# A change to a kernel

A Trainium2 kernel in raw Bass. Each change is traced through the code before it is run; then its result is given, and at the end why.

## The inputs

From the reference program:

~~~python
D_MODEL = 1024
BATCH = 1
SEQ = 256
DEPTH = 1
CTX_LEN = 256
GRID_W = 64
N_MIXERS = 2
EPS = 1e-6
N_MOD = 6
HG_EXPAND = 128
HG_HEADS = D_MODEL // HG_EXPAND
HG_DV = D_MODEL // HG_HEADS
HG_CHUNK = 64
N_HG_PROJ = 5
POOL_WINDOWS = (2, 4, 8, 16)
POOL_GROUPS = len(POOL_WINDOWS)
POOL_GDIM = D_MODEL // POOL_GROUPS
N_EXPERTS = 16
N_EXPERT_GROUPS = 4
EXPERTS_PER_GROUP = N_EXPERTS // N_EXPERT_GROUPS
TOP_K = 2
D_EXPERT = 256
DEPTH_2 = 4
CHUNK = 64
N_MIXERS_2 = 3
N_RET = (DEPTH_2 + 2) // 3
N_CONV = (DEPTH_2 + 1) // 3
N_SB = DEPTH_2 // 3
RET_HEADS = 4
RET_DK = D_MODEL // RET_HEADS
RET_DV = 2 * D_MODEL // RET_HEADS
ROPE_BASE = 10000.0
CONV_WIDTH = 31
SB_HEADS = 16
SB_DH = D_MODEL // SB_HEADS
SB_BLOCK = 128
D_FF = 4 * D_MODEL
_drawn_inputs = setup_inputs
def setup_inputs(seed=0):
    out = dict(first_inputs(seed))
    for name, value in second_inputs(seed + 1).items():
        if name != "x":
            out[name + "_2"] = value
    return out
def setup_inputs(seed=0):
    import zlib
    import numpy as np
    out = dict(_drawn_inputs(seed))
    spreads = {}
    factors = {'ctx': 3.501,
     'c_ctx': 4.236,
     'hg_lb_fwd': 2.786,
     'hg_lb_bwd': 2.729,
     'ret_q_norm_2': 3.88,
     'ret_k_norm_2': 3.925,
     'ret_gn_w_2': 4.004,
     'ret_gn_b_2': 7.964,
     'conv_pw1_b_2': 8.0,
     'conv_dw_b_2': 5.817,
     'conv_ln_w_2': 5.491,
     'conv_ln_b_2': 8.0,
     'conv_pw2_b_2': 7.091,
     'sb_q_norm_2': 8.0,
     'sb_k_norm_2': 26.847,
     'final_norm_2': 8.208}
    for name, (base, spread) in spreads.items():
        noise = np.random.default_rng([zlib.crc32(name.encode()), seed]).standard_normal(out[name].shape)
        drawn = base * np.exp(spread * noise) if base else spread * noise
        out[name] = __import__('jax').numpy.asarray(drawn.astype(out[name].dtype))
    for name, factor in factors.items():
        out[name] = (out[name] * factor).astype(out[name].dtype)
    return out
~~~

## The kernel

This version passes the check below. Parts that the changes do not touch are left out, as marked.

~~~python
from contextlib import ExitStack
import concourse.bass as bass
from concourse import mybir
F32 = mybir.dt.float32
F32R = mybir.dt.float32r
I32 = mybir.dt.int32
ALU = mybir.AluOpType
ACT = mybir.ActivationFunctionType
AX = mybir.AxisListType.X
MUL, ADD, SUB = ALU.mult, ALU.add, ALU.subtract
# ... lines 11 to 16 stand in the diff
C_END = 1792
C_RET, C_COS, C_SIN, C_SB, C_LT, C_MOE = 1792, 3328, 3584, 3840, 4224, 4240
C_ALL = 5016
# ... lines 20 to 42 left out
    def at(self, *event):
        return self.sem, self.table[event] if self.counted else 1
    def last(self):
        return self.sem, self.n
class Landed:
# ... lines 48 to 52 left out
    def all(self, n):
        return self.sem, 16 * n
class Banks:
# ... lines 56 to 58 left out
    def hold(self, pe, bank, *use):
        for name, value in self.freed.get(self.now.get(bank), ()):
            pe.wait_ge(self.signals[name].sem, value)
        self.now[bank] = use
        self.place[use] = bank
        return bank
# ... lines 65 to 68 left out
    def of(self, *use):
        return self.place.get(use, 0)
    def free(self, use, *signals):
        self.freed[use] = [(s.name, s.n) for s in signals]
RING, SIDE = (4, 5, 6, 7), (1, 2, 3)
# ... lines 74 to 153 left out
def build(nc, I, out, table):
    with ExitStack() as ctx:
        sem = lambda n: ctx.enter_context(nc.semaphore(n))
        sb = lambda n, s, d=F32: ctx.enter_context(nc.sbuf_tensor(n, s, d))
# ... lines 158 to 162 left out
        prj, trn, mm = signal("pe_project"), signal("pe_transpose"), signal("pe_product")
        whi_, ahi, aps, act = signal("act_weight_hi"), signal("act_hi"), signal("act_evacuate"), signal("act_other")
        wlv, vlo, vps, xr, vec = (signal("dve_weight_lo"), signal("dve_lo"), signal("dve_evacuate"),
# ... lines 166 to 171 left out
        xin, consts = (Landed(sem(n)) for n in ("x_landed", "consts_landed"))
# ... lines 173 to 177 left out
        banks = Banks(signals, table.setdefault("place", {}), table.setdefault("freed", {}))
        bank = [ctx.enter_context(nc.psum_tensor(f"bank{i}", [128, 512], F32)) for i in range(8)]
        X = [sb(f"X{i}", [128, D])[:, :] for i in range(2)]
# ... lines 181 to 185 left out
        CST = sb("CST", [128, C_END])
        PRM = sb("PRM", [128, 548])
        SM = sb("SM", [128, 256])
# ... lines 189 to 192 left out
        RWB = sb("RWB", [128, 144])
        ar = lambda o, n: ARENA[:, o:o + n]
        ident, ones = CST[:, C_ID:C_ID + 128], CST[:, C_ONE:C_ONE + 128]
        quads = CST[:, C_SEL:C_SEL + 32]
# ... lines 197 to 214 left out
        col, pt, at = {}, [], 0
# ... lines 216 to 226 left out
        HX, HC = [h[:, :, 0:256] for h in H16], [h[:, :, 256:512] for h in H16]
# ... lines 228 to 232 left out
        FT, FTC = eight(ar(2048, 2048)), eight(ar(4096, 2048))
# ... lines 234 to 236 left out
        MODT = SM[:, 80:144].rearrange("p (v t) -> p v t", t=16)
        slot = {0: 0, 1: 1, 3: 2, 4: 3}
        MRS = [G1B[:, 0:512], G2B[:, 512:1024]]
        MS = SM[:, 224:256]
        CSR = G2B[:, 0:256]
        sh1 = MODT[:, 0, :].rearrange("p (t v) -> p v t", v=2)
        sh2 = MODT[:, 2, :].rearrange("p (t v) -> p v t", v=2)[:, 0, :]
# ... lines 244 to 264 left out
        PG = [ar(4352 + 640 * i, 640) for i in range(2)]
        PT = [YH[:, 1024 + 256 * b:1280 + 256 * b] for b in range(4)] + [YL[:, 1024:1280]]
        PLACES = ((4,), (0, 1), (2, 3))
        FTB = ar(2048, 1024)
# ... lines 269 to 273 left out
        sg, sel, rk, wts = z(0, 32), z(32, 32), z(64, 32), z(96, 32)
        cc1, cc2 = z(128, 128), z(256, 128)
        gs, gr, gx, cnt, tot = z(384, 8), z(392, 8), z(400, 8), z(408, 8), z(424, 4)
# ... lines 277 to 283 stand in the diff
        def y_of(b, h):
            if h == 0:
                return YB0
# ... lines 287 to 289 left out
        HW = H16[0]
        HF = [HW[:, :, 0:256], HW[:, :, 256:512]]
# ... lines 292 to 296 left out
        RQK = [ar(2048 * s, 2048).rearrange("p (h m n) -> p h m n", h=4, m=2) for s in range(2)]
# ... lines 298 to 304 left out
        QG = [two(ar(11008, 512)), two(ar(13056, 512))]
# ... lines 306 to 339 left out
        INTO = {stage: HF if stage[0] == "ffn" else H8 for stage in CLOSE}
        gain_of = lambda stage, k: prm(GAIN[stage][0], GAIN[stage][1] + k)
        low_ready = lambda stage, q: (plo if q % 2 and stage not in CLOSE else vlo).at("n", stage, q)
        def load_rows(queue, k, landed):
            r, dst = 0, pt[k][0]
            for what, n in PARAMS[k]:
                ap = I[what]
                if what == "conv_dw_w_2":
                    src = ap.rearrange("o w (t p) -> (o w t) p", p=128)[124 * (k - 4):124 * (k - 3), :]
                    queue.dma_start(dst[r:r + n, :], src).then_inc(*landed())
                elif what in ("sb_q_norm_2", "sb_k_norm_2"):
                    queue.dma_start(dst[r:r + 1, 0:64], ap).then_inc(*landed())
                    queue.dma_start(dst[r:r + 1, 64:128], ap).then_inc(*landed())
                elif len(ap.shape) == 1:
                    queue.dma_start(dst[r:r + n, :], ap.rearrange("(t p) -> t p", p=128)).then_inc(*landed())
# ... lines 355 to 358 left out
        def sync_program(sp):
            state, moe = {}, base["moe"]
            def load(i):
                if i >= len(items):
                    return
                src, nk, nn = items[i]
# ... lines 365 to 367 left out
                if moe + 47 <= i < moe + 60 and i != moe + 49:
                    src = src(state["group"])
                if held[i] is not None:
                    sp.wait_ge(*wlow(held[i]))
                elif i < NR:
                    sp.wait_ge(*prj.at("mod_rows", MOD_FIRST[i // 2]))
# ... lines 374 to 382 left out
            def load_mod(n):
# ... lines 384 to 394 left out
                src = I["w_mod"][0][512 * half:512 * half + 512, 512 * c:512 * c + 512]
# ... lines 396 to 466 left out
        def tensor_program(pe):
            state = {"next": 0, "late": 0}
            def take():
                i = state["next"]
                state["next"] += 1
                nk = items[i][1]
                pe.wait_ge(*wlow(i))
                return i, [w[i % NS][:, :].rearrange("p (k n) -> p k n", k=nk) for w in (whi, wlo)]
# ... lines 475 to 478 left out
            def proj_b(use, acts=None, n=256, ready=None, group=RING, between=None):
                a = acts or H8
                bs = [banks.next(pe, group, "b", use, m) for m in range(n // 256)]
                i, w = take()
                if ready in CLOSE:
                    for q in range(4):
# ... lines 485 to 493 left out
                        pe.wait_ge(*vlo.at("n", ready, q))
                        for k in (2 * q, 2 * q + 1):
                            for m in range(2):
                                ps, c = bank[bs[0]][:, 256 * m:256 * m + 256], slice(128 * m, 128 * m + 128)
                                x = pe.matmul(ps, w[0][:, k, c], a[1][:, k, 0:n], start=False, stop=k == 7,
                                              skip_group_check=True)
# ... lines 500 to 514 left out
            def proj_w(use, ready=None):
                bs = [banks.next(pe, RING, "b", use, m) for m in range(2)]
                i, w = take()
                for k in range(8):
                    if ready is not None and k % 2 == 0:
                        if k == 2 and ready in CLOSE:
                            turned(ready, 1)
# ... lines 522 to 534 stand in the diff
            def proj_a(stage, acts, k0, begin, end):
                i, w = take()
                for h in range(2):
                    for m in range(2):
                        q = 2 * m + h
                        if begin:
                            banks.hold(pe, q, "acc", stage, q)
# ... lines 542 to 555 left out
            def columns(k, last=None):
                b = banks.next(pe, RING, "columns", k)
                for g in range(k, (last or k) + 1):
                    src, n, off = pt[g]
                    x = pe.transpose(bank[b][:, off - pt[k][2]:off - pt[k][2] + n], src[0:n, :], ident[0:n, 0:n])
                x.then_inc(*trn("columns", last or k))
            def rms_rows(stage):
                banks.hold(pe, 0, "rms", stage)
                pe.wait_ge(*vec.at("rstd", stage))
                for i in range(2):
                    x = pe.matmul(bank[0][:, 128 * i:128 * i + 128], ST[:, 8 + i:9 + i].to_broadcast([128, 128]), ident,
                                  start=True, stop=True)
                x.then_inc(*mm("rms", stage))
            def turned(stage, half):
                before = PREVIOUS[stage]
                for q in (2 * half, 2 * half + 1):
# ... lines 572 to 582 left out
                    x.then_inc(*trn("norm", stage, q))
            def norm(stage, xs, before=None, late=False, apart=()):
                for q in range(4):
                    if before is not None:
                        pe.wait_ge(*xr.at("x", before, q // 2))
                        pe.wait_ge(*xr.at("x", before, 2 + q // 2))
                    if q < len(apart):
                        b = banks.hold(pe, apart[q], "norm", stage, q)
                    else:
                        b = banks.next(pe, RING, "norm", stage, q)
                    for m in range(2):
                        for i in range(2):
                            k = 2 * q + m
                            x = pe.transpose(bank[b][:, 256 * m + 128 * i:256 * m + 128 * i + 128],
                                             xs[i][:, 128 * k:128 * k + 128], ident)
                    x.then_inc(*trn("norm", stage, q))
                if not late:
                    rms_rows(stage)
            def mod_rows(j):
                c = MOD_FIRST[j]
                b = banks.next(pe, SIDE, "mod_rows", c)
                if j == 0:
                    pe.wait_ge(*act.at("silu"))
                for k in range(8):
                    if k % 4 == 0:
                        pe.wait_ge(s_modf[2 * j + k // 4], 16)
                    w, t = MFIRST[2 * j + k // 4][:, 512 * (k % 4):512 * (k % 4) + 512], 32 * (k % 4)
                    x = pe.matmul(bank[b][t:t + 32, :], CSR[:, 32 * k:32 * k + 32], w, start=k < 4,
                                  stop=k >= 4)
                x.then_inc(*prj("mod_rows", c))
            def mod_cols(j):
                c = MOD_FIRST[j]
                b = banks.next(pe, SIDE, "mod_cols", c)
                pe.wait_ge(*act.at("mod_rows", c))
# ... lines 617 to 630 left out
            def warm(count):
                b = banks.next(pe, RING, "warm", count)
                pe.wait_ge(*vec.at("zeros"))
                for _ in range(count):
                    x = pe.matmul(bank[b][:, 0:256], HXX[:, 0:128], HXX[:, 0:256], start=True, stop=True)
                x.then_inc(*mm("warm", count))
                banks.free(("warm", count), mm)
            def unit_scores(u):
# ... lines 639 to 648 left out
                for h in range(2):
                    b = banks.hold(pe, 2 + h, "kdt", u, h)
                    for i in range(4):
                        src = (kd2[:, h, 0:128], kd2[:, h, 128:256], tmp[:, h, 256:384], tmp[:, h, 384:512])[i]
                        x = pe.transpose(bank[b][:, 128 * i:128 * i + 128], src, ident)
                    x.then_inc(*trn("kdt", u, h))
            def unit_state(u):
# ... lines 656 to 659 left out
                bs = [banks.hold(pe, 1 + h, "state", u, h) for h in range(2)]
# ... lines 661 to 713 left out
            def shifts():
                b = banks.next(pe, RING, "shifts")
                pe.wait_ge(*router.all(3))
                pe.wait_ge(*vps.at("mod_cols", 7))
                for k in range(8):
                    x = pe.matmul(bank[b][:, 0:16], sh2[:, k:k + 1].to_broadcast([128, 128]), rw[:, k, :], start=k == 0,
                                  stop=k == 7)
                x.then_inc(*mm("shifts"))
            def hgrn():
                warm(5)
                pe.wait_ge(*first.all(3))
                columns(0)
                warm(3)
                mod_rows(0)
# ... lines 728 to 742 stand in the diff
                    if j == 0:
                        pe.wait_ge(*cin.all(2))
                        norm("hg_c", XC, late=True, apart=SIDE)
                        rms_rows("hg_c")
                    if j == 1:
                        pe.wait_ge(*rows.all(17))
                        columns(2, 5)
                pe.wait_ge(*vlo.at("n", "hg_c", 3))
                for c in range(2):
                    for half in range(2):
# ... lines 753 to 762 left out
                        pe.wait_ge(*consts.all(1))
# ... lines 764 to 790 left out
                for j in range(4):
                    pe.wait_ge(*vlo.at("hg_y", j))
                    proj_a("hg", Y8, 2 * j, j == 0, j == 3)
                    if j == 0:
                        spread(2)
                        sums(3)
# ... lines 797 to 802 stand in the diff
                        bk = (0, 2)[c - 10]
                        if k == 0:
                            banks.hold(pe, bk, "mod_rows", c)
# ... lines 806 to 808 left out
                        x = pe.matmul(bank[bk][t:t + 32, :], cs[:, k, 0:1].to_broadcast([128, 32]), w, start=k < 4,
# ... lines 810 to 813 left out
                def mod_spread(c):
                    banks.hold(pe, 3, "mod_cols", c)
                    pe.wait_ge(*act.at("mod_rows", c))
                    rows = (G1B[:, 512:1024], G1B[:, 0:512])[c - 10]
                    pe.matmul(bank[3][:, :], quads[:, 0:1].to_broadcast([128, 128]), rows, start=True, stop=True).then_inc(
                        *trn("mod_cols", c))
                def gathered(b, piece, bk):
                    if b == 1:
                        pe.wait_ge(*vec.at("places", 1))
                    banks.hold(pe, bk, "gather", b, piece)
                    for k in range(4 * piece, 4 * piece + 4):
                        c = slice(128 * k, 128 * k + 128)
                        for i in range(2):
                            p = PG[i][:, 128 * b:128 * b + 128]
# ... lines 828 to 833 stand in the diff
                        for i in range(2):
                            x = pe.transpose(bank[3][:, 256 * (b % 2) + 128 * i:256 * (b % 2) + 128 * i + 128],
                                             PL[i][:, 128 * b:128 * b + 128], ident)
# ... lines 837 to 845 left out
                def hidden(n, half):
# ... lines 847 to 849 left out
                    if n % 4 == 0:
                        pe.wait_ge(*vlo.at("h", b, half))
# ... lines 852 to 858 left out
                def turn(n):
                    bk = 1 if n < 19 else 6
# ... lines 861 to 865 left out
                def down(n):
                    b, j = divmod(n, 4)
                    pe.wait_ge(*vlo.at("moe_at", n))
# ... lines 869 to 883 left out
                def scatter(b, h):
# ... lines 885 to 888 left out
                    for part in range(2):
                        if part:
                            pe.wait_ge(*vlo.at("moe_y", b, h))
# ... lines 892 to 901 left out
                for q in range(4):
# ... lines 903 to 905 left out
                    for m in range(2):
                        for i in range(2):
                            k = 2 * q + m
                            x = pe.transpose(bank[b][:, 256 * m + 128 * i:256 * m + 128 * i + 128],
                                             X[i][:, 128 * k:128 * k + 128], ident)
                    x.then_inc(*trn("norm", "moe", q))
                    if q == 1:
                        mod_late(4)
                banks.hold(pe, 7, "router")
                pe.wait_ge(*vec.at("rws"))
# ... lines 916 to 929 stand in the diff
                g = [gr[:, 4 * i:4 * i + 4] for i in range(2)]
                pe.matmul(bank[3][:, 0:4], UT, g[0], start=True, stop=True)
                pe.matmul(bank[3][:, 4:8], ones, g[0], start=True, stop=False)
# ... lines 933 to 941 stand in the diff
                for n in range(21):
                    b = n // 4
                    if n < 20:
# ... lines 945 to 965 left out
            def ffn(i):
                st = ("ffn", i)
                for j in range(17):
                    if j < 16:
                        proj_w((st, j), ready=st if j == 0 else None)
                    if j:
                        pe.wait_ge(*vlo.at(st, "y", j - 1))
                        proj_a(st, Y8, 2 * ((j - 1) % 4), j == 1, j == 16)
                        prj.also("y_free", st, j - 1)
            def ret(i):
# ... lines 976 to 996 left out
                for h in range(5):
# ... lines 998 to 1019 left out
                    if h:
                        pe.wait_ge(*vlo.at(st, h - 1, 0))
# ... lines 1022 to 1037 left out
            def conv():
# ... lines 1039 to 1044 left out
                bs = banks.next(pe, RING, "ln_sum")
# ... lines 1046 to 1180 left out
        def scalar_program(ac):
            state = {"next": 0}
            def split(i):
                if i >= len(items):
                    return
                ac.wait_ge(s_ld[place[i]], 16 * had[i])
                if i >= NS:
                    ac.wait_ge(*prj.at("item", i - NS))
                ac.copy(whi[i % NS][:, :], raw[place[i]][:, :]).then_inc(*whi_("w", i))
            def take(count=1):
                for _ in range(count):
                    state["next"] += 1
                    split(state["next"] + NS - 2)
# ... lines 1194 to 1200 left out
            def rstd(stage):
                ac.wait_ge(*vec.at("mean2", stage))
                ac.activation(ST[:, 12:14], ST[:, 10:12], ACT.Sqrt, bias=eps, scale=1.0 / D).then_inc(*act("rms", stage))
            def norm(stage, dst, shifted=False, late=False, ft=FT):
                if not late:
                    rstd(stage)
                for q in range(4):
                    ac.wait_ge(*(vec if shifted else vps).at("ft", stage, q))
                    ac.copy(dst[0][:, 2 * q:2 * q + 2, :], ft[:, 2 * q:2 * q + 2, :]).then_inc(*ahi("n", stage, q))
# ... lines 1210 to 1214 left out
            def seam(stage):
# ... lines 1216 to 1218 left out
                def high_part(q):
                    b = banks.of("norm", then, q)
                    ac.wait_ge(*trn.at("norm", then, q))
# ... lines 1222 to 1264 left out
            def hgrn():
# ... lines 1266 to 1275 left out
                def mod_out(j):
                    c = MOD_FIRST[j]
                    ac.wait_ge(*prj.at("mod_rows", c))
                    if j >= 2:
                        ac.wait_ge(*trn.at("mod_cols", MOD_FIRST[j - 2]))
                    b = banks.of("mod_rows", c)
                    ac.copy(MRS[j % 2], bank[b][:, :]).then_inc(*act("mod_rows", c))
                    banks.free(("mod_rows", c), act)
                def normed(q):
                    ac.wait_ge(*vec.at("ft", "hg_x", q))
                    ac.copy(HX[0][:, 2 * q:2 * q + 2, :], FT[:, 2 * q:2 * q + 2, :]).then_inc(*ahi("n", "hg_x", q))
                for d in range(2):
# ... lines 1288 to 1306 stand in the diff
                split(2)
                for j in range(4):
                    take()
                    if j == 0:
                        norm("hg_c", HC, shifted=True, late=True, ft=FTC)
# ... lines 1312 to 1315 left out
                for c in range(2):
# ... lines 1317 to 1319 left out
                    for m in (1, 3):
                        ac.copy(VT[:, m, 512 * c:512 * c + 512], bank[m][:, :]).then_inc(*aps("v", c, m))
# ... lines 1322 to 1341 left out
                def high(p):
                    s = slice(2 * p, 2 * p + 2)
                    ac.wait_ge(*vec.at("hg_y", p))
                    ac.copy(Y8[0][:, s, :], QO[:, s, :]).then_inc(*ahi("hg_y", p))
                for u in range(8):
                    ac.wait_ge(*trn.at("kdt", u, 0))
                    b = banks.of("kdt", u, 0)
                    ac.copy(KDT[:, 0, :, :], bank[b][:, :]).then_inc(*aps("kdt", u))
# ... lines 1350 to 1378 left out
            def moe():
                def mod_rows(c):
                    ac.wait_ge(*mm.at("mod_late", c, 1))
                    ac.copy((G1B[:, 512:1024], G1B[:, 0:512])[c - 10], bank[(0, 2)[c - 10]][:, :]).then_inc(
# ... lines 1383 to 1399 stand in the diff
                    ac.wait_ge(*prj.at("moe_y", b, h))
                    if b and h == 0:
                        ac.wait_ge(*mm.at("scatter", b - 1, 0))
                    if b == 4 and h:
                        ac.wait_ge(*mm.at("scatter", 0, 1))
                    ac.copy(y_of(b, h)[0], bank[4 + h][:, :]).then_inc(*ahi("moe_y", b, h))
# ... lines 1406 to 1409 left out
                def rows_out(q):
                    b = banks.of("norm", "moe", q)
                    ac.wait_ge(*trn.at("norm", "moe", q))
                    ac.copy(FT[:, 2 * q:2 * q + 2, :], bank[b][:, :]).then_inc(*aps("ft", "moe", q))
                    banks.free(("norm", "moe", q), aps)
                square(0)
                square(2)
                rows_out(0)
                rows_out(1)
# ... lines 1419 to 1432 stand in the diff
                    b = n // 4
                    if 0 < n < 20:
                        take()
                    if n:
                        bk = banks.of("moe_turn", n - 1)
# ... lines 1438 to 1440 left out
                        ac.copy(AT_[(n - 1) % 2][0], bank[bk][:, 0:256]).then_inc(*ahi("moe_at", n - 1))
# ... lines 1442 to 1450 left out
                    if n in (1, 4, 5):
                        r = (1, 4, 5).index(n)
                        ac.wait_ge(*trn.at("places", r))
                        for y in PLACES[r]:
                            ac.copy(PT[y], bank[3][:, 256 * (y % 2):256 * (y % 2) + 256]).then_inc(*aps("places", r))
# ... lines 1456 to 1473 left out
            def ffn(i):
                st = ("ffn", i)
                for j in range(17):
                    if j < 16:
# ... lines 1478 to 1481 left out
                        for m in range(2):
                            b = banks.of("b", (st, j), m)
                            ac.copy(TL[j % 2][:, m, :], bank[b][:, 256:512]).then_inc(*aps("low", st, j))
# ... lines 1485 to 1487 left out
                        ac.copy(yslot(j)[0], TU[j % 2]).then_inc(*ahi(st, "y", j))
# ... lines 1489 to 1693 left out
        def vector_program(ve):
            state = {"next": 0}
            def split(i):
                if i < len(items):
                    ve.wait_ge(*whi_.at("w", i))
                    ve.tensor_tensor(wlo[i % NS][:, :], raw[place[i]][:, :], f32(whi[i % NS][:, :]), SUB).then_inc(
                        *wlv("w", i))
            def take(count=1):
                for _ in range(count):
                    state["next"] += 1
                    split(state["next"] + NS - 2)
            def own(ins):
                ins.then_inc(*vec())
                ve.wait_ge(*vec.last())
# ... lines 1708 to 1713 left out
            def rstd(stage, before, at=0):
                ve.wait_ge(*act.at("x2", before, at + 3))
                p = ST[:, at:at + 4].rearrange("p (i h) -> p i h", h=2)
                ve.tensor_tensor(ST[:, 10:12], p[:, :, 0], p[:, :, 1], ADD).then_inc(*vec("mean2", stage))
                ve.wait_ge(*act.at("rms", stage))
                ve.reciprocal(ST[:, 8:10], ST[:, 12:14]).then_inc(*vec("rstd", stage))
                if stage == ("ret", 0):
                    ve.wait_ge(*vec.last())
                    ve.tensor_tensor(ST[:, 8:10], ST[:, 8:10], R1[:, 0:2], MUL).then_inc(*vec())
                    ve.tensor_tensor(ST[:, 12:14], ST[:, 12:14], R1[:, 2:4], MUL).then_inc(*vec("rstd", stage))
            def rows_of(stage):
                ve.wait_ge(*mm.at("rms", stage))
                ve.tensor_copy(RBC[:, :], bank[0][:, 0:256]).then_inc(*vps("rms", stage))
                banks.free(("rms", stage), vps)
                ve.wait_ge(*vps.last())
            def rms_rows(stage, before, at=0):
                rstd(stage, before, at)
                rows_of(stage)
            def norm(stage, scale, shift, dst, before, at=0, late=False):
                if not late:
                    rms_rows(stage, before, at)
                def low_part(q):
                    kk = slice(2 * q, 2 * q + 2)
                    ve.wait_ge(*ahi.at("n", stage, q))
                    ve.tensor_tensor(dst[1][:, kk, :], FT[:, kk, :], f32(dst[0][:, kk, :]), SUB).then_inc(
                        *vlo("n", stage, q))
                for q in range(4):
                    b = banks.of("norm", stage, q)
                    ve.wait_ge(*trn.at("norm", stage, q))
                    for m in range(2):
                        k = 2 * q + m
                        src, sc = bank[b][:, 256 * m:256 * m + 256], scale[:, k:k + 1]
                        if late:
                            x = ve.tensor_scalar(FT[:, k, :], src, sc, None, MUL)
                        else:
                            x = ve.scalar_tensor_tensor(FT[:, k, :], src, sc, RBC[:, :], MUL, MUL)
                        if m == 1 or shift is not None:
                            x.then_inc(*vps("ft", stage, q))
                    banks.free(("norm", stage, q), vps)
                    if shift is not None:
                        ve.wait_ge(*vps.last())
                        for m in range(2):
                            k = 2 * q + m
                            ve.tensor_scalar(FT[:, k, :], FT[:, k, :], shift[:, k:k + 1], None, ADD).then_inc(
                                *vec("ft", stage, q))
                    if q in (1, 3):
                        low_part(q - 1)
# ... lines 1761 to 1779 left out
            def seam(stage, factor=None):
                then = NEXT[stage]
                def low_part(q):
                    b, dst = banks.of("norm", then, q), INTO[then]
# ... lines 1784 to 1874 left out
            def unit_state(u):
                d = u % 2
                order = [0, 1, 2] if d == 0 else [3, 2, 1]
                bs = [banks.of("state", u, n) for n in range(3)]
# ... lines 1879 to 1881 left out
                for h in range(2):
                    ve.tensor_copy(SA[:, h, 0, :], bank[bs[h]][:, 0:128]).then_inc(*vec())
# ... lines 1884 to 1892 left out
            def hgrn():
# ... lines 1894 to 1912 left out
                def normalized(v):
                    stage, ft = (("hg_x", FT), ("hg_c", FTC))[v]
                    for q in range(4):
                        b = banks.of("norm", stage, q)
                        ve.wait_ge(*trn.at("norm", stage, q))
# ... lines 1918 to 1920 left out
                def modulated(v, q):
                    stage, ft = (("hg_x", FT), ("hg_c", FTC))[v]
                    ve.wait_ge(*vps.at("hat", stage, q))
                    for k in (2 * q, 2 * q + 1):
                        ve.tensor_scalar(ft[:, k, :], ft[:, k, :], MS[:, 8 * v + k:8 * v + k + 1], sh1[:, v, k:k + 1], MUL,
                                         ADD).then_inc(*vec("ft", stage, q))
                def low_part(v, q):
                    stage, ft, dst = (("hg_x", FT, HX), ("hg_c", FTC, HC))[v]
                    kk = slice(2 * q, 2 * q + 2)
                    ve.wait_ge(*ahi.at("n", stage, q))
                    ve.tensor_tensor(dst[1][:, kk, :], ft[:, kk, :], f32(dst[0][:, kk, :]), SUB).then_inc(
# ... lines 1932 to 1939 left out
                for d, name in enumerate(("hg_lb_fwd", "hg_lb_bwd")):
# ... lines 1941 to 1943 left out
                    ve.tensor_tensor(e0, a0, mx, SUB).then_inc(*vec())
                    ve.tensor_tensor(e1, a1, mx, SUB).then_inc(*vec("lb_max", d))
                    ve.wait_ge(*act.at("lb", d))
                    own(ve.tensor_tensor(mx, e0, e1, ADD))
# ... lines 1948 to 1970 stand in the diff
                normalized(1)
                for q in range(4):
                    modulated(1, q)
# ... lines 1974 to 1992 left out
                ve.wait_ge(*consts.all(1))
# ... lines 1994 to 2022 left out
                def scaled(p):
# ... lines 2024 to 2029 left out
                    ve.tensor_tensor(Y8[1][:, y, :], QO[:, y, :], f32(Y8[0][:, y, :]), SUB).then_inc(*vlo("hg_y", p))
# ... lines 2031 to 2068 left out
                add_gated("hg", G1B)
            def rank(dst, v, n, tie, c1, c2):
                g = v.shape[1]
# ... lines 2072 to 2082 stand in the diff
                    hh, hl = HT[b % 2]
                    ve.wait_ge(*ahi.at("h", b, piece))
                    ve.tensor_tensor(hl[:, 4 * piece:4 * piece + 4, :], FTB[:, o:o + 512].rearrange("p (k n) -> p k n", k=4),
                                     f32(hh[:, 4 * piece:4 * piece + 4, :]), SUB).then_inc(*vlo("h", b, piece))
                def outputs(b, h):
                    y = y_of(b, h)
                    ve.wait_ge(*ahi.at("moe_y", b, h))
                    ve.tensor_tensor(y[1], bank[4 + h][:, :], f32(y[0]), SUB).then_inc(*vlo("moe_y", b, h))
                    banks.free(("moe_y", b, h), vlo)
                def rows_out(q):
                    b = banks.of("norm", "moe", q)
                    ve.wait_ge(*trn.at("norm", "moe", q))
                    ve.tensor_copy(FT[:, 2 * q:2 * q + 2, :], two(bank[b][:, :])).then_inc(*vps("ft", "moe", q))
                    banks.free(("norm", "moe", q), vps)
# ... lines 2097 to 2103 stand in the diff
                    ve.scalar_tensor_tensor(sg[:, 16 * i:16 * i + 16], bank[7][:, 256 + 16 * i:272 + 16 * i],
                                            ST[:, 8 + i:9 + i], SHL, MUL, ADD).then_inc(*vec("logits"))
                banks.free(("router",), vec)
                ve.wait_ge(*router.all(4))
                halves = lambda ap: ap.rearrange("p (i e) -> p i e", i=2)
                quads = lambda ap: ap.rearrange("p (g e) -> p g e", e=4)
                c1, c2 = (t.rearrange("p (g i j) -> p g i j", g=8, i=4) for t in (cc1, cc2))
# ... lines 2111 to 2116 left out
                own(ve.tensor_reduce(gs, quads(sel), AX, ADD))
                rank(quads(gr), quads(gs), 4, LT, c1[:, 0:2], c2[:, 0:2])
                own(ve.tensor_scalar(gr, gr, 0.5, None, ALU.is_lt))
                vec.also("groups")
                own(ve.tensor_tensor(quads(rk), quads(rk), gr.rearrange("p (g e) -> p g e", e=1).to_broadcast([128, 8, 4]),
                                     MUL))
                own(ve.tensor_tensor(gx, gr, GROW, MUL))
                own(ve.tensor_reduce(base_, quads(gx), AX, ADD))
                own(ve.tensor_scalar(away, base_, -1.0, 384.0, MUL, ADD))
# ... lines 2126 to 2134 stand in the diff
                    ve.tensor_scalar(PG[i][:, 0:128], IOTA[:, 0:128], spot[:, i:i + 1], ST[:, 8 + i:9 + i], ALU.is_equal,
                                     MUL).then_inc(*vec("places", 0))
                own(ve.tensor_tensor(wts, rk, sg, MUL))
                own(ve.tensor_reduce(den, halves(wts), AX, ADD))
# ... lines 2139 to 2141 left out
                own(ve.tensor_reduce(quads(cwt), wts.rearrange("p (i g j) -> p i j g", i=2, g=4), AX, ADD))
                for i in range(2):
                    ve.tensor_scalar(PL[i], IOTA, spot[:, i:i + 1], None, ALU.is_equal).then_inc(*vec())
                own(ve.tensor_scalar(tot[0:1, :], bank[3][0:1, 8:12], 128.5, None, ALU.is_ge))
                own(ve.tensor_tensor(tot[0:1, :], tot[0:1, :], GROW[0:1, 0:4], MUL))
# ... lines 2147 to 2160 stand in the diff
                ve.wait_ge(*mm.at("weights"))
# ... lines 2162 to 2168 stand in the diff
                        mod_cols(n + 2)
                    if 0 < n < 20:
                        take()
                    if n:
                        bk = banks.of("moe_turn", n - 1)
                        ah, al = AT_[(n - 1) % 2]
                        ve.wait_ge(*ahi.at("moe_at", n - 1))
                        ve.tensor_tensor(al, bank[bk][:, 0:256].rearrange("p (k n) -> p k n", k=2), f32(ah), SUB).then_inc(
                            *vlo("moe_at", n - 1))
# ... lines 2178 to 2209 left out
                ve.wait_ge(*fgl.all(1))
# ... lines 2211 to 2215 left out
            def ffn(i):
                st = ("ffn", i)
                for j in range(16):
# ... lines 2219 to 2224 left out
                    ve.wait_ge(*aps.at("low", st, j))
# ... lines 2226 to 2232 left out
                    ve.tensor_tensor(yslot(j)[1], th, f32(yslot(j)[0]), SUB).then_inc(*vlo(st, "y", j))
# ... lines 2234 to 2242 left out
            def ret(i):
                st = ("ret", i)
                ve.wait_ge(*retc[i].all(1))
                def rotate(h8):
                    g, dst = QG[h8 % 2], RQK[h8 // 4][:, h8 % 4, :, :]
# ... lines 2248 to 2250 left out
                    ve.tensor_tensor(dst[:, 0, :], m1[:, 0, :], m2[:, 1, :], SUB).then_inc(*vec())
# ... lines 2252 to 2389 left out
            def stick():
# ... lines 2391 to 2446 left out
                def low(q):
                    b = banks.of("sb_y", q)
                    ve.wait_ge(*ahi.at("sb_y", q))
                    y = slice(2 * q, 2 * q + 2)
                    ve.tensor_tensor(Y8[1][:, y, :], two(bank[b][:, :]), f32(Y8[0][:, y, :]), SUB).then_inc(*vlo("sb_y", q))
                    banks.free(("sb_y", q), vlo)
# ... lines 2453 to 2496 left out
            ve.wait_ge(*finl.all(1))
            for i in range(2):
                ve.scalar_tensor_tensor(XN[i], X[i][:, :], ST[:, 8 + i:9 + i], FN, MUL, MUL).then_inc(*vec("final", i))
        def pool_program(po):
            def norm(stage, dst, ft=FT):
                for q in (1, 3):
                    kk = slice(2 * q, 2 * q + 2)
                    po.wait_ge(*ahi.at("n", stage, q))
                    po.tensor_tensor(dst[1][:, kk, :], ft[:, kk, :], f32(dst[0][:, kk, :]), SUB).then_inc(
                        *plo("n", stage, q))
# ... lines 2507 to 2521 left out
def constants():
# ... lines 2523 to 2542 left out
    f = np.float32(10000.0) ** (-np.arange(128, dtype=np.float32) / np.float32(128))
    ang = (np.arange(256, dtype=np.float32)[None, :] * f[:, None].astype(np.float32)).astype(np.float64)
    c[:, C_COS:C_COS + 256] = np.cos(ang)
    c[:, C_SIN:C_SIN + 256] = np.sin(ang)
    diag = np.where(p[None, :] < p[:, None], 0.0, NEG)
    c[:, C_SB:C_SB + 128] = diag
    c[:, C_SB + 256:C_SB + 384] = diag
# ... lines 2550 to 2556 stand in the diff
    import concourse.bacc as _bacc
    from concourse import mybir as _mybir
    from concourse.bass_utils import run_bass_kernel_spmd as _run
    table, arrays = {}, {}
    for _ in range(2):
# ... lines 2562 to 2571 left out
~~~

## The check

Each version is built for the chip and then run in the instruction-level simulator with its race detector on. The run must end, and the outputs must be finite and agree with the reference within bounds. A version can fail by a data race, a semaphore race, a deadlock, NaN or inf, wrong values, a read of memory that it has not written, or a refusal by the build. The simulator fills memory that was never written with NaN and refuses most reads of bytes that still belong to an earlier tile. The race detector takes semaphore waits and drains, with what follows from them, as order. Queue order serves between TensorE's matmuls and transposes, except in the row-tile case below; on another engine it does not order a compute instruction's write after an earlier compute instruction's read, whatever the distance. It also counts as data races, when nothing orders them, two engines on one PSUM bank and 32-partition quadrant, reads included; two matmuls from different row tiles of one tiling mode into one bank and quadrant; and two Pool instructions in which different Q7 cores both read or both write the same 16 partitions, the cores being counted from each operand's start partition. A wait on an engine's compute instruction covers its earlier compute instructions. Most reads of SBUF or PSUM bytes last written under another tensor's name are refused, padding included.

## Change 1, to the kernel above

~~~diff
--- before.py
+++ after.py
@@ -11,6 +11,7 @@
 D = 1024
 EPS = 1e-6
 NEG = -1e30
+LEAST = 1.1754944e-38
 NR, NS = 3, 4
 C_ID, C_SEL, C_BLK, C_ONE, C_MF, C_MB, C_RF, C_RB = 0, 128, 256, 384, 512, 640, 768, 1280
 C_FIRST = 160
@@ -277,7 +278,7 @@
         den, rank_, over, spot, base_, away = (z(432 + 2 * k, 2) for k in range(6))
         CW, cwt = SM[:, 18:38], SM[:, 38:46]
         rw = RW.rearrange("p (k e) -> p k e", k=8)
-        LGT = ar(9600, 256)[0:16, :]
+        LGT = ar(9600, 256)
         AG = [ar(9472 + 512 * i, 256) for i in range(2)]
         AU = [ar(9472 + 512 * i + 256, 256) for i in range(2)]
         AT_ = [[t[:, 256 * i:256 * i + 256].rearrange("p (k n) -> p k n", k=2) for t in (YH, YL)] for i in range(2)]
@@ -522,13 +523,12 @@
                         pe.wait_ge(*low_ready(ready, k // 2))
                     for m in range(2):
                         c = slice(128 * m, 128 * m + 128)
-                        if k:
-                            pe.matmul(bank[bs[m]][:, 0:256], w[1][:, k, c], HW[:, k, 0:256], start=False, stop=False,
-                                      skip_group_check=True)
-                        x = pe.matmul(bank[bs[m]][:, :], w[0][:, k, c], HW[:, k, :], start=k == 0, stop=k == 7,
-                                      skip_group_check=True)
-                        if not k:
-                            pe.matmul(bank[bs[m]][:, 0:256], w[1][:, k, c], HW[:, k, 0:256], start=False, stop=False,
+                        pe.matmul(bank[bs[m]][:, :], w[0][:, k, c], HW[:, k, :], start=k == 0, stop=False,
+                                  skip_group_check=True)
+                for m in range(2):
+                    for k in range(8):
+                        c = slice(128 * m, 128 * m + 128)
+                        x = pe.matmul(bank[bs[m]][:, 0:256], w[1][:, k, c], HW[:, k, 0:256], start=False, stop=k == 7,
                                       skip_group_check=True)
                 x.then_inc(*prj("item", i))
                 prj.also("b", use)
@@ -728,15 +728,14 @@
                 pe.wait_ge(*early.all(6))
                 columns(1)
                 mod_rows(1)
+                pe.wait_ge(*xin.all(2))
+                norm("hg_x", X, late=True)
+                rms_rows("hg_x")
                 mod_cols(0)
                 mod_cols(1)
-                pe.wait_ge(*xin.all(2))
-                norm("hg_x", X, late=True)
                 mod_rows(2)
-                rms_rows("hg_x")
+                mod_rows(3)
                 mod_cols(2)
-                warm(4)
-                mod_rows(3)
                 mod_cols(3)
                 for j in range(4):
                     proj_b(("q", j), H16, 256, "hg_x" if j == 0 else None)
@@ -797,6 +796,12 @@
                     if j == 1:
                         spread(3)
             def moe():
+                def fill(at, count):
+                    banks.hold(pe, 5, "fill", at)
+                    for _ in range(count):
+                        x = pe.matmul(bank[5][:, 0:128], ident, ident, start=True, stop=True)
+                    x.then_inc(*mm("fill", at))
+                    banks.free(("fill", at), mm)
                 def mod_late(count):
                     for n in range(state["late"], state["late"] + count):
                         c, k = 10 + n // 8, n % 8
@@ -828,6 +833,15 @@
                             o = bank[bk][:, 128 * (k % 4):128 * (k % 4) + 128]
                             x = pe.matmul(o, X[i][:, c], p, start=i == 0, stop=i == 1)
                     x.then_inc(*mm("gather", b, piece))
+                def first_gathered(piece):
+                    for e in range(2):
+                        b = banks.hold(pe, ((4, 5), (7, 1))[piece][e], "gather", 0, piece, e)
+                        for m in range(2):
+                            k = 4 * piece + 2 * e + m
+                            for i in range(2):
+                                x = pe.matmul(bank[b][:, 128 * m:128 * m + 128], X[i][:, 128 * k:128 * k + 128],
+                                              PG[i][:, 0:128], start=i == 0, stop=i == 1)
+                        x.then_inc(*mm("gather", 0, piece, e))
                 def places(r):
                     banks.hold(pe, 3, "places", r)
                     for b in PLACES[r]:
@@ -916,14 +930,17 @@
                 for k in range(8):
                     if k % 2 == 0:
                         pe.wait_ge(*(aps if k < 4 else vps).at("ft", "moe", k // 2))
-                    x = pe.matmul(bank[7][0:16, 0:256], rw[:, k, :], FT[:, k, :], start=k == 0, stop=k == 7)
+                    t = 32 * (k % 4)
+                    x = pe.matmul(bank[7][t:t + 32, 0:256], RWB[:, 16 * k:16 * k + 32], FT[:, k, :], start=k < 4, stop=k >= 4)
                 x.then_inc(*mm("router"))
                 mod_late(4)
                 pe.wait_ge(*aps.at("logits"))
                 for i in range(2):
-                    x = pe.transpose(bank[7][:, 256 + 16 * i:272 + 16 * i], LGT[:, 128 * i:128 * i + 128], ident[0:16, 0:16])
+                    x = pe.matmul(bank[7][:, 256 + 16 * i:272 + 16 * i], LGT[:, 128 * i:128 * i + 128], quads[:, 0:16],
+                                  start=True, stop=True)
                 x.then_inc(*trn("logits"))
                 mod_late(8)
+                fill(0, 14)
                 banks.hold(pe, 3, "counts")
                 pe.wait_ge(*router.all(4))
                 pe.wait_ge(*vec.at("groups"))
@@ -933,9 +950,10 @@
                 pe.matmul(bank[3][:, 4:8], UT, g[1], start=False, stop=True)
                 pe.matmul(bank[3][:, 8:12], ones, g[0], start=True, stop=False)
                 pe.matmul(bank[3][:, 8:12], ones, g[1], start=False, stop=True).then_inc(*mm("counts"))
+                fill(1, 9)
                 pe.wait_ge(*vec.at("places", 0))
-                gathered(0, 0, 4)
-                gathered(0, 1, 5)
+                first_gathered(0)
+                first_gathered(1)
                 pe.wait_ge(*vec.at("chosen"))
                 banks.hold(pe, 3, "weights")
                 weights_of(0, 0).then_inc(*mm("weights"))
@@ -1288,19 +1306,19 @@
                     ac.wait_ge(*vec.at("lb_max", d))
                     ac.activation(SM[:, 58:74], SM[:, 58:74], ACT.Exp).then_inc(*act("lb", d))
                 mod_out(0)
-                mod_out(1)
                 ac.wait_ge(*mm.at("warm", 3))
                 ac.wait_ge(*xin.all(2))
                 sum_squares(X, "hg_x")
                 rstd("hg_x")
-                mod_out(2)
+                mod_out(1)
                 normed(0)
                 normed(1)
+                mod_out(2)
+                split(0)
+                split(1)
                 mod_out(3)
-                split(0)
                 normed(2)
                 normed(3)
-                split(1)
                 ac.wait_ge(*cin.all(2))
                 sum_squares(XC, "hg_c", 4)
                 rstd("hg_c")
@@ -1383,17 +1401,21 @@
                         *act("mod_rows", c))
                     banks.free(("mod_rows", c), act)
                 def modulated(b, piece):
-                    bk = banks.of("gather", b, piece)
-                    ac.wait_ge(*mm.at("gather", b, piece))
+                    bk = banks.of("gather", b, piece) if b else banks.of("gather", 0, piece, 0)
                     if b:
+                        ac.wait_ge(*mm.at("gather", b, piece))
                         ac.wait_ge(*vlo.at("h", b - 1, piece))
-                    for k in range(4 * piece, 4 * piece + 4):
+                    else:
+                        ac.wait_ge(*mm.at("gather", 0, piece, 0))
+                    for k in range(4 * piece, 4 * piece + (4 if b else 2)):
                         o = 128 * (k % 4)
                         ac.activation(FTB[:, 128 * k:128 * k + 128], bank[bk][:, o:o + 128], ACT.Identity,
                                       scale=MS[:, 16 + k:17 + k], bias=sh2[:, k:k + 1]).then_inc(*act("ftb", b, piece))
-                    banks.free(("gather", b, piece), act)
+                    banks.free(("gather", b, piece) if b else ("gather", 0, piece, 0), act)
                 def high(b, piece):
-                    ac.wait_ge(*(vec if b == 0 and piece else act).at("ftb", b, piece))
+                    ac.wait_ge(*act.at("ftb", b, piece))
+                    if b == 0:
+                        ac.wait_ge(*vec.at("ftb", 0, piece))
                     o = 512 * piece
                     ac.copy(HT[b % 2][0][:, 4 * piece:4 * piece + 4, :], FTB[:, o:o + 512]).then_inc(*ahi("h", b, piece))
                 def outputs(b, h):
@@ -1419,14 +1441,14 @@
                 square(1)
                 square(3)
                 rstd("moe")
-                take()
                 ac.wait_ge(*mm.at("router"))
-                ac.copy(LGT, bank[7][0:16, 0:256]).then_inc(*aps("logits"))
+                ac.copy(LGT, bank[7][:, 0:256]).then_inc(*aps("logits"))
                 ac.wait_ge(*vec.at("logits"))
                 ac.activation(sg, sg, ACT.Sigmoid).then_inc(*aps("router"))
-                take()
+                take(2)
                 modulated(0, 0)
                 high(0, 0)
+                modulated(0, 1)
                 high(0, 1)
                 mod_rows(10)
                 for n in range(21):
@@ -1948,23 +1970,23 @@
                     own(ve.reciprocal(mx, mx))
                     own(ve.tensor_tensor(LB[:, 8 * d:8 * d + 8], e0, mx, MUL))
                     own(ve.tensor_tensor(LB1[:, 8 * d:8 * d + 8], e1, mx, MUL))
+                rstd("hg_x", "hg_x")
+                rows_of("hg_x")
                 mod_cols(0)
                 mod_cols(2)
                 scales_of(0)
-                rstd("hg_x", "hg_x")
-                rows_of("hg_x")
                 normalized(0)
                 modulated(0, 0)
                 modulated(0, 1)
+                split(0)
                 low_part(0, 0)
+                split(1)
                 mod_cols(1)
                 mod_cols(3)
                 scales_of(1)
                 modulated(0, 2)
                 modulated(0, 3)
-                split(0)
                 low_part(0, 2)
-                split(1)
                 rstd("hg_c", "hg_c", 4)
                 split(2)
                 rows_of("hg_c")
@@ -2072,11 +2094,9 @@
                 vi = v.rearrange("p g (i j) -> p g i j", j=1).to_broadcast([128, g, n, n])
                 vj = v.rearrange("p g (i j) -> p g i j", i=1).to_broadcast([128, g, n, n])
                 tt = tie.rearrange("p (g i j) -> p g i j", g=1, i=n).to_broadcast([128, g, n, n])
-                own(ve.tensor_tensor(c1, vj, vi, ALU.is_gt))
-                own(ve.tensor_tensor(c2, vj, vi, ALU.is_equal))
-                own(ve.tensor_tensor(c2, c2, tt, MUL))
-                own(ve.tensor_tensor(c1, c1, c2, ADD))
-                own(ve.tensor_reduce(dst, c1, AX, ADD))
+                own(ve.tensor_tensor(c1, vj, vi, SUB))
+                own(ve.tensor_tensor(c2, c1, tt, ALU.is_gt))
+                own(ve.tensor_reduce(dst, c2, AX, ADD))
             def moe():
                 def low(b, piece):
                     o = 512 * piece
@@ -2097,7 +2117,6 @@
                 rows_out(2)
                 rows_out(3)
                 rstd("moe", "hg")
-                take()
                 ve.wait_ge(*vec.last())
                 ve.wait_ge(*trn.at("logits"))
                 for i in range(2):
@@ -2126,9 +2145,8 @@
                 ve.wait_ge(*mm.at("counts"))
                 own(ve.tensor_tensor(cnt, bank[3][:, 0:8], gr, MUL))
                 own(ve.tensor_reduce(rank_, quads(cnt), AX, ADD))
-                own(ve.tensor_scalar(over, rank_, 127.5, None, ALU.is_ge))
-                own(ve.tensor_tensor(spot, rank_, base_, ADD))
-                own(ve.tensor_tensor(over, over, away, MUL))
+                ve.tensor_tensor(spot, rank_, base_, ADD).then_inc(*vec())
+                own(ve.scalar_tensor_tensor(over, rank_, 127.5, away, ALU.is_ge, MUL))
                 own(ve.tensor_tensor(spot, spot, over, ADD))
                 ve.wait_ge(*mm.at("mod_late", 10, 0))
                 for i in range(2):
@@ -2147,14 +2165,14 @@
                 own(ve.tensor_reduce(den[0:1, 0:1], tot[0:1, :], AX, ADD))
                 ve.tensor_scalar(GI[0:1, 0:1], den[0:1, 0:1], 1.0 / 128, None, MUL).then_inc(*vec("chosen"))
                 banks.free(("counts",), vec)
-                low(0, 0)
-                ve.wait_ge(*mm.at("gather", 0, 1))
-                for k in range(4, 8):
-                    o = 128 * (k % 4)
-                    ve.tensor_scalar(FTB[:, 128 * k:128 * k + 128], bank[5][:, o:o + 128], MS[:, 16 + k:17 + k],
-                                     sh2[:, k:k + 1], MUL, ADD).then_inc(*vec("ftb", 0, 1))
-                banks.free(("gather", 0, 1), vec)
-                low(0, 1)
+                for piece in range(2):
+                    ve.wait_ge(*mm.at("gather", 0, piece, 1))
+                    for k in (4 * piece + 2, 4 * piece + 3):
+                        src = bank[(5, 1)[piece]][:, 128 * (k % 2):128 * (k % 2) + 128]
+                        ve.tensor_scalar(FTB[:, 128 * k:128 * k + 128], src, MS[:, 16 + k:17 + k],
+                                         sh2[:, k:k + 1], MUL, ADD).then_inc(*vec("ftb", 0, piece))
+                    banks.free(("gather", 0, piece, 1), vec)
+                    low(0, piece)
                 for i in range(2):
                     ve.tensor_scalar(PG[i][:, 128:640], IOTA[:, 128:640], spot[:, i:i + 1], ST[:, 8 + i:9 + i],
                                      ALU.is_equal, MUL).then_inc(*vec("places", 1))
@@ -2162,7 +2180,7 @@
                 ve.tensor_copy(CW[:, 0:4], bank[3][:, 0:4]).then_inc(*vps("weights"))
                 banks.free(("weights",), vps)
                 ve.wait_ge(*vps.last())
-                take()
+                take(2)
                 for n in range(21):
                     b = n // 4
                     if n in (8, 9):
@@ -2550,7 +2568,7 @@
     c[:, C_MOE:C_MOE + 640] = np.arange(640)[None, :]
     c[:, C_MOE + 640:C_MOE + 768] = p[:, None] < p[None, :]
     c[:, C_MOE + 768:C_MOE + 776] = 128.0 * (np.arange(8)[None, :] % 4)
-    c[:, C_LT:C_LT + 16] = (np.arange(4)[None, :] < np.arange(4)[:, None]).reshape(-1)
+    c[:, C_LT:C_LT + 16] = np.where(np.arange(4)[None, :] < np.arange(4)[:, None], -LEAST, 0.0).reshape(-1)
     return c
 def kernel(**inputs):
     import numpy as _np
~~~

### Trace

1. Hunks in order.
   - `LEAST` is a new constant.
   - `LGT` grows from 16 to 128 partitions at ARENA 9600:9856.
   - `proj_w` issues all high-weight products first, then the low-weight ones.
   - PE `hgrn` moves `norm`/`rms_rows` ahead of `mod_cols(0)`, swaps `mod_rows(3)` and `mod_cols(2)`, and drops `warm(4)`.
   - `fill` is new on bank 5. `first_gathered` is new on banks 4, 5, 7, 1.
   - The router product uses four column tiles of bank 7, and the logits are summed through `quads`.
   - ACT `hgrn` reorders `mod_out` and `split`. ACT `moe` changes `modulated`, `high` and the takes.
   - DVE `hgrn` is reordered, `rank` has three ops, `over`/`spot` are fused, the first-block modulation is shared, and the takes are moved.
   - The LT constants become -LEAST or 0.

2. `proj_w`. For k=0 both banks get `start=True` over 512 columns, so bits are cleared and columns 0:512 are written. For k=1..7 the full-width products add. The low-weight loop adds into 0:256 with `start=False`, onto bits already set. The sum holds the same terms. Are the operands ready? The k loop keeps the `low_ready` waits, so by the second loop every HW slice has been awaited, and `take` waited `wlow(i)` for both weights. Columns 256:512 never see `stop=True`; the Trainium skill's PSUM page says the last-matmul flag has no effect, and the calls carry `skip_group_check=True`. The last `x` follows every product of both banks, so "item" and "b" cover all reads. Closed.

3. PE/ACT/DVE order in `hgrn`: does a cycle appear?
   - PE does rows 0, rows 1, norm, `rms_rows`. The last needs DVE `rstd`, which needs ACT `sum_squares` and `rstd`. Before them ACT has the `lb_max` waits, which DVE meets ahead of its `rstd`, and `mod_out(0)` and `warm` 3, both already issued by PE. DVE runs `rstd`/`rows_of` before any `mod_cols`. Progress.
   - ACT `mod_out(1)` lets PE do cols 0 and 1. DVE takes `mod_cols(0)`, `mod_cols(2)` first; if `MOD_FIRST` pairs these with j=0,1, as in the passing order, they are served.
   - With SIDE rotating 1,2,3: rows 0→1, rows 1→2, cols 0→3, cols 1→1, rows 2→2, rows 3→3, cols 2→1, cols 3→2. Rows 3 needs DVE to have freed cols 0, which it does before `normalized`. Cols 2 needs `mod_out(2)`, which follows `normed(1)`; that needs DVE `modulated(0,1)`, which needs only the first two column sets.
   - DVE `split(0)` awaits ACT `split(0)`, after `mod_out(2)`, after rows 2. DVE `mod_cols(1)` and `(3)` then need cols 2 and 3, both reachable. `warm(4)` has no printed waiter.
   No cycle.

4. ACT `split(0)` and `split(1)` now run before `mod_out(3)`, thus possibly while `mod_rows(3)` reads `MFIRST[6]` and `[7]`. Do `whi[0]`, `whi[1]`, `wlo[0]` or `wlo[1]` share those bytes? The staging slots do have their own guard, `sp.wait_ge(*prj.at("mod_rows", MOD_FIRST[i // 2]))` for i<NR=3, so `raw` overlays j=0 and j=1 tiles. The definition of `MFIRST` is left out; nothing printed places tiles 6 and 7 in a weight slot. An open risk of a race, not a finding.

5. Router. `bank[7][t:t+32, 0:256]` with t=0,32,64,96 for k=0..3 has `start=True`, and k=4..7 adds. Zero regions are per quadrant, so the four starts do not disturb one another, and all 128 rows are written. The stationary slice `RWB[:, 16*k:16*k+32]` ends at 144 for k=7, exactly the width of `RWB`. Columns 128:144 feed rows 112:128 and get weight 0 in the sum, so they need only be written and finite. Their writer is among left-out lines; the allocation of 144 already exists while the experts need 8·16=128, which suggests, without proving it, that the tail is prepared. The rest rests on `vec.at("rws")`.

6. Logits. `quads[:, 0:1].to_broadcast` already sums four quadrants in `mod_spread`, so column e picks partitions e, 32+e, 64+e, 96+e. The product of LGT [128,128] with `quads[:,0:16]` gives [128 tokens,16], the shape that DVE reads. PE waits `aps.at("logits")`, so ACT has left bank 7. LGT widened: a 128-row tenant of 9600:9856 would already have met the old 16 rows, and AG/AU overwrite it only later. Closed for the printed tenants.

7. `fill`. The f32 identity product into `bank[5][:,0:128]` awaits the preceding user through `hold`. The free records `mm`, so `fill(1)` and then `first_gathered(0)` wait on it. `ident` comes from constants already used. Nothing reads the result.

8. `first_gathered`. Piece 0 writes k=0,1 in bank 4 and k=2,3 in bank 5; piece 1 writes k=4,5 in bank 7 and k=6,7 in bank 1. Offsets are 0 and 128. ACT reads bank of (0,piece,0) at `128*(k%4)`: k=0,1 and k=4,5 both give 0,128. DVE reads `(5,1)[piece]` at `128*(k%2)`: k=2,3 and 6,7 give 0,128. They agree. Each engine has its own bank, so no ACT/DVE collision. Bank 7 is held behind `banks.free(("router",), vec)`. Keys with e match in hold, of and free.

9. FTB. ACT writes k=0,1,4,5 and DVE 2,3,6,7, disjoint. `high` awaits both signals, so `copy` sees a complete half; `low` awaits `ahi`. ACT `modulated(1,·)` awaits `vlo("h",0,·)`, after all reads. FT aliasing: both engines are past `mm router`, DVE through `trn logits`. Cycle? ftb(0,0) → ACT `high(0,0)` → DVE `low(0,0)`; ACT `modulated(0,1)` and DVE ftb(0,1), neither waiting for the other, → ACT `high(0,1)`. It runs through. DVE starts after "chosen", whose inputs need no ACT step stuck behind `high`.

10. `rank`. The difference is vj-vi and the threshold is -LEAST for j<i. Equal values give 0 > -LEAST, true for j<i only; larger gives true; smaller gives a negative at or below -LEAST unless subnormal. Matches the old tie rule. `over` is (rank≥127.5)·away; `spot` is ordered by the following `own`.

11. Takes. ACT splits both items after the sigmoid, DVE both after "weights". PE takes no moe item before `weights_of`. Could a late modulation load queue behind an item load that awaits a delayed `wlow`, while DVE awaits `mm.at("mod_late", 10, 0)`? The queue order of `load` and `load_mod` is left out, so this stays unproved.

12. No printed line breaks order, values or legality. The riskiest new access is the read of `RWB[:, 128:144]` at k=7, apparently closed by the existing 144-wide allocation and the `vec.at("rws")` wait; behind it stand the early splits and the moved takes. The forecast is a pass, with doubt from those hidden lines.

Verdict before the run: it passes the check (chance of passing: 69 in 100).

### Result

The version passed the check.

## Why change 1 passed

A near version failed with a data race:

~~~text
PsumBankConflict: PSUM bank conflict (core 0): DVE READ(bank4) and the earlier Activation READ(bank4) both use PSUM bank 4, partitions 0-31, and nothing orders them: the earlier instruction is Activation instruction #217 and engine DVE is only synchronized with Activation instructions through #213.
Prior Instruction I-12718 : ACT Activation out=[dt.float32@ARENA_set+2176:[[14848, 128], [1, 128]]] in=[dt.float32@bank4_set+128:[[512, 128], [1, 128]], dt.float32@SM_set+114:[[256, 128], [2, 1]], dt.float32@SM_set+241:[[256, 128], [1, 1]], 0] func=ActivationFunctionType.Identity  update:S[act_other]++1
[cut]
~~~

From that version to this one:

~~~diff
--- before.py
+++ after.py
@@ -834,4 +834,13 @@
                             x = pe.matmul(o, X[i][:, c], p, start=i == 0, stop=i == 1)
                     x.then_inc(*mm("gather", b, piece))
+                def first_gathered(piece):
+                    for e in range(2):
+                        b = banks.hold(pe, ((4, 5), (7, 1))[piece][e], "gather", 0, piece, e)
+                        for m in range(2):
+                            k = 4 * piece + 2 * e + m
+                            for i in range(2):
+                                x = pe.matmul(bank[b][:, 128 * m:128 * m + 128], X[i][:, 128 * k:128 * k + 128],
+                                              PG[i][:, 0:128], start=i == 0, stop=i == 1)
+                        x.then_inc(*mm("gather", 0, piece, e))
                 def places(r):
                     banks.hold(pe, 3, "places", r)
@@ -944,6 +953,6 @@
                 fill(1, 9)
                 pe.wait_ge(*vec.at("places", 0))
-                gathered(0, 0, 4)
-                gathered(0, 1, 5)
+                first_gathered(0)
+                first_gathered(1)
                 pe.wait_ge(*vec.at("chosen"))
                 banks.hold(pe, 3, "weights")
@@ -1393,14 +1402,15 @@
                     banks.free(("mod_rows", c), act)
                 def modulated(b, piece):
-                    bk = banks.of("gather", b, piece)
-                    ac.wait_ge(*mm.at("gather", b, piece))
+                    bk = banks.of("gather", b, piece) if b else banks.of("gather", 0, piece, 0)
                     if b:
+                        ac.wait_ge(*mm.at("gather", b, piece))
                         ac.wait_ge(*vlo.at("h", b - 1, piece))
+                    else:
+                        ac.wait_ge(*mm.at("gather", 0, piece, 0))
                     for k in range(4 * piece, 4 * piece + (4 if b else 2)):
                         o = 128 * (k % 4)
                         ac.activation(FTB[:, 128 * k:128 * k + 128], bank[bk][:, o:o + 128], ACT.Identity,
                                       scale=MS[:, 16 + k:17 + k], bias=sh2[:, k:k + 1]).then_inc(*act("ftb", b, piece))
-                    if b:
-                        banks.free(("gather", b, piece), act)
+                    banks.free(("gather", b, piece) if b else ("gather", 0, piece, 0), act)
                 def high(b, piece):
                     ac.wait_ge(*act.at("ftb", b, piece))
@@ -2157,11 +2167,11 @@
                 banks.free(("counts",), vec)
                 for piece in range(2):
-                    ve.wait_ge(*mm.at("gather", 0, piece))
+                    ve.wait_ge(*mm.at("gather", 0, piece, 1))
                     for k in (4 * piece + 2, 4 * piece + 3):
-                        o = 128 * (k % 4)
-                        ve.tensor_scalar(FTB[:, 128 * k:128 * k + 128], bank[4 + piece][:, o:o + 128], MS[:, 16 + k:17 + k],
+                        src = bank[(5, 1)[piece]][:, 128 * (k % 2):128 * (k % 2) + 128]
+                        ve.tensor_scalar(FTB[:, 128 * k:128 * k + 128], src, MS[:, 16 + k:17 + k],
                                          sh2[:, k:k + 1], MUL, ADD).then_inc(*vec("ftb", 0, piece))
+                    banks.free(("gather", 0, piece, 1), vec)
                     low(0, piece)
-                    banks.free(("gather", 0, piece), vlo)
                 for i in range(2):
                     ve.tensor_scalar(PG[i][:, 128:640], IOTA[:, 128:640], spot[:, i:i + 1], ST[:, 8 + i:9 + i],
~~~

The easiest place to break was the first block's modulation, each piece of which ACT and DVE now share without order between their reads. The check counts two engines on one PSUM bank and quadrant as a race, reads included; the skill's PSUM page says the same and reports wrong data for read against read.

`first_gathered` closes it with `((4, 5), (7, 1))[piece][e]`: the e=0 products go to banks 4 and 7, the e=1 products to 5 and 1. ACT reads `banks.of("gather", 0, piece, 0)`, DVE reads `bank[(5, 1)[piece]]`, so no bank has two readers. Each bank has its own `mm("gather", 0, piece, e)` and its own `free`.

The near version put a whole piece in one bank: `gathered(0, 0, 4)`, with DVE reading `bank[4 + piece][:, o:o + 128]` and ACT the other half. DVE waited only for `mm.at("gather", 0, piece)`. The message matches: DVE READ of bank4 against ACT instruction #217, an Identity activation reading bank4 from column 128 and writing ARENA 2176, which is FTB for k=1; DVE was synchronized only through #213. Different columns of the bank did not help.

The trace in hindsight. The forecast was right, and step 8 decided it: banks 4 and 7 for ACT, 5 and 1 for DVE, "Each engine has its own bank".

Step 11's "DVE both after "weights"" holds for the moe takes, since `take(2)` follows the `weights` copy.

Step 3 leaned on an unseen `MOD_FIRST` pairing, step 4 on the unseen `MFIRST` placement, step 5 on the unseen writer of `RWB[:, 128:144]`, step 11 on the unseen load order. The pass settles these four doubts for the simulator; on a chip, not run.

To carry over. When work on one PSUM tile is divided between ACT and DVE with no wait between them, check that each engine's half lies in its own bank, since disjoint columns of one bank and quadrant still collide, even read against read.
